# A change to a kernel

A Trainium2 kernel in raw Bass. Each change is traced through the code before it is run; then its result is given, and at the end why.

## The inputs

From the reference program:

~~~python
D_MODEL = 1024
BATCH = 1
SEQ = 256
DEPTH = 1
GRID_W = 64
CTX_LEN = 256
EPS = 1e-6
N_MOD = 6
SGU_WIDTH = 1024
SGU_CHUNK = 128
SGU_GROUPS = 8
SGU_GROUP_DIM = SGU_WIDTH // SGU_GROUPS
GLA_HEADS = 4
GLA_KEY_DIM = D_MODEL // 2
GLA_VAL_DIM = D_MODEL
GLA_HEAD_K = GLA_KEY_DIM // GLA_HEADS
GLA_HEAD_V = GLA_VAL_DIM // GLA_HEADS
GLA_RANK = 16
GLA_GATE_NORMALIZER = 16.0
GLA_CHUNK = 64
D_FF = 2816
CONV_K = 3
IN_SPLITS = (SGU_WIDTH, SGU_WIDTH, GLA_KEY_DIM, GLA_VAL_DIM, D_MODEL, D_MODEL, GLA_KEY_DIM, GLA_VAL_DIM, 2 * GLA_RANK)
D_IN = sum(IN_SPLITS)
OFF_KVG = sum(IN_SPLITS[:6])
DEPTH_2 = 2
N_MIXERS = 2
N_META = 16
GDN_HEADS = 8
GDN_HEAD_DIM = 128
GDN_WIDTH = GDN_HEADS * GDN_HEAD_DIM
GDN_CONV = 4
CHUNK = 64
META_PAD = (-N_META) % CHUNK
SC_WIDTH = D_MODEL
SC_CONV = 3
FFN_CONV = 3
N_LAYERS_A = (DEPTH_2 + 1) // 2
N_LAYERS_B = DEPTH_2 // 2
ALPHA = (2.0 * DEPTH_2) ** 0.25
BETA_INIT = (8.0 * DEPTH_2) ** -0.25
LN_EPS = 1e-5
RMS_EPS = 1e-6
L2_EPS = 1e-6
def setup_inputs(seed=0):
    out = dict(first_inputs(seed))
    for name, value in second_inputs(seed + 1).items():
        if name != "x":
            out[name + "_2"] = value
    return out
def setup_inputs(seed=0):
    import zlib
    import numpy as np
    out = dict(_drawn_inputs(seed))
    spreads = {}
    factors = {'c_ctx': 3.712,
     'b_ada': 4.296,
     'sgu_ln_g': 7.745,
     'sgu_ln_b': 64.0,
     'sgu_b': 3.903,
     'gla_b2': 8.0,
     'gla_norm_g': 4.202,
     'ffn_conv_b': 8.0,
     'a_norm_2': 22.965}
    for name, (base, spread) in spreads.items():
        noise = np.random.default_rng([zlib.crc32(name.encode()), seed]).standard_normal(out[name].shape)
        drawn = base * np.exp(spread * noise) if base else spread * noise
        out[name] = __import__('jax').numpy.asarray(drawn.astype(out[name].dtype))
    for name, factor in factors.items():
        out[name] = (out[name] * factor).astype(out[name].dtype)
    return out
~~~

## The kernel

This version passes the check below. Parts that the changes do not touch are left out, as marked.

~~~python
from contextlib import ExitStack
import numpy as np
import concourse.bass as bass
from concourse import mybir
F32 = mybir.dt.float32
F32R = mybir.dt.float32r
I32 = mybir.dt.int32
ALU = mybir.AluOpType
ACT = mybir.ActivationFunctionType
ds = bass.ds
P = 128
D = 1024
KD = D // P
N1 = 256
META = 16
N2 = META + N1
FF = 2816
KF = FF // P
HG, DK, DV = 4, 128, 256
RANK = 16
GC = 64
GRID = 64
HN = 8
ALPHA = 4.0 ** 0.25
SLOTS = 4
UB = 8
CHUNKS = [(0, 128), (128, 128), (256, 16)]
# ... lines 28 to 53 left out
LOG2P = 7
def bass_two_blocks(nc, a, out):
    ctx = ExitStack()
    with ctx:
        base = nc.sbuf_base + (-nc.sbuf_base) % 64
        where = [base]
        def at(name, shape, offset, dt=F32):
            return nc.alloc_sbuf_tensor_at(name, shape, dt, offset=offset)
# ... lines 62 to 71 left out
        area_a = where[0]
        a_hi = sb("a_hi", [P, KD, 2 * N1], F32R)
        a_lo = sb("a_lo", [P, KD, 2 * N1], F32R)
        ident = sb("ident", [P, P])
        averages = sb("averages", [P, 4, P])
        over_d, over_dv, over_dh, ones = (averages[:, i] for i in range(4))
        levels = sb("levels", [P, LOG2P + 1, P])
# ... lines 79 to 86 left out
        eps6 = sb("eps6", [P, 2])
# ... lines 88 to 99 left out
        area_s = where[0]
        sq = sb("sq", [P, KD, N2])
        arena = where[0]
# ... lines 103 to 157 left out
        gbuf = at("gbuf", [P, 2, N2], off + 6528)
        gfull = at("gfull", [P, 2, N2], off + 8704)
        ucv = at("ucv", [P, KD, N2], arena)
        pbuf = at("pbuf", [P, 2, N2], off + 8704)
# ... lines 162 to 170 stand in the diff
        s2 = at("s2", [P, HN, P], arena + 60928)
        sel = at("sel", [HN, HN, P], arena + 65024)
        tok = at("tok", [HN, 10, N2], arena + 69120)
        tokm = at("tokm", [HN, N2], arena + 80000)
        toks = at("toks", [P, 3, 5, HN], arena + 81088)
# ... lines 176 to 178 left out
        wba = at("wba", [P, KD, 2 * HN], arena + 81728)
        pick = at("pick", [P, HN, HN], arena + 82240)
        cb = []
# ... lines 182 to 197 stand in the diff
            cb.append(B)
        vnew2 = at("vnew2", [P, HN, P], area_x)
        banks = [ctx.enter_context(nc.psum_tensor(f"bank{i}", [P, 512], F32)) for i in range(8)]
        def sems(names):
            return [sem(n) for n in names.split()]
        landed = [sem(f"landed{i}") for i in range(SLOTS)]
        hi_ready, lo_ready, unit_used, banks_free = sems("hi_ready lo_ready unit_used banks_free")
        first_in, small_in, w2_in, c_in, ctx_in, x_in, wlr_in = sems("first_in small_in w2_in c_in ctx_in x_in wlr_in")
        sgu_in, h_in, gdn_in, fills = sems("sgu_in h_in gdn_in fills")
        ada_in = sems("ada_in0 ada_in1")
        row_in = sems("row_in0 row_in1 row_in2 row_in3 row_in4 row_in5")
        modrow_ready, mod_flipped = sems("modrow_ready mod_flipped")
        ada_done, mod_taken, gain_ready, row_used, csil_ready, masks_ready = sems(
            "ada_done mod_taken gain_ready row_used csil_ready masks_ready")
        full_ready, xr_ready = sems("full_ready xr_ready")
        act_seq, dve_seq = sems("act_seq dve_seq")
        sq_ready, ms_ready, std_ready, mean_ready, cent_ready, normed = sems(
            "sq_ready ms_ready std_ready mean_ready cent_ready normed")
        split_hi, split_ready = sems("split_hi split_ready")
        w2_ready, w2_split, wlr_ready, wlr_rest, lr_hi, sc_clear = sems("w2_ready w2_split wlr_ready wlr_rest lr_hi sc_clear")
        lr_done, lr_ready, z_done, t_ready, log_ready, decay_ready = sems(
            "lr_done lr_ready z_done t_ready log_ready decay_ready")
        vs_var, vs_std, vn_ready, sgu_done, mixed_used, gated = sems("vs_var vs_std vn_ready sgu_done mixed_used gated")
        diff_ready, exps_ready, kd_ready, ks_ready, qk_ready = sems("diff_ready exps_ready kd_ready ks_ready qk_ready")
        kt_done, kt_ready, sc_done, sc_ready, o_done, o_taken, up_done, st0_ready, st1_ready = sems(
            "kt_done kt_ready sc_done sc_ready o_done o_taken up_done st0_ready st1_ready")
        osq_ready, oms_done, ostd_ready, ob_ready, merged = sems("osq_ready oms_done ostd_ready ob_ready merged")
        conv_seq, conv_done, act_done, glu_done, g_rounded, g_ready = sems(
            "conv_seq conv_done act_done glu_done g_rounded g_ready")
        p_used, u_seq = sems("p_used u_seq")
        conv4_seq, conv4_done, conv4_act = sems("conv4_seq conv4_done conv4_act")
# ... lines 229 to 242 stand in the diff
        whole = (a_hi, a_lo)
        half0 = (a_hi[:, :, 0:N1], a_lo[:, :, 0:N1])
        half1 = (a_hi[:, :, N1:], a_lo[:, :, N1:])
        def out_of(name):
            return TILE0[name] + TILES_OF[name] + 4
# ... lines 248 to 253 stand in the diff
        vnews = [cb[0]["ml0"], cb[1]["ml0"], vnew2]
        def octet(bs, cols, rows):
            per = HN // len(bs)
            return [(slice(per * i, per * i + per),
                     banks[b][0:rows, 0:per * cols].rearrange("p (h m) -> p h m", h=per)) for i, b in enumerate(bs)]
        def quad(bank, cols, rows=None):
# ... lines 260 to 262 left out
        def _(sp):
# ... lines 264 to 288 left out
            u0 = 0
            for name, parts in STREAMS:
# ... lines 291 to 361 left out
                if first * 4 < n:
                    with sp.Fori(first, n // 4) as it:
                        for s in range(SLOTS):
                            sp.wait_ge(lo_ready, it * 4 + (u0 + s - 3))
# ... lines 366 to 372 left out
        def _(pool):
            pool.memset(zeros[:], 0.0).then_inc(fills, 1)
            pool.memset(eps6[:, 0:1], 1e-6).then_inc(fills, 1)
            pool.memset(eps6[:, 1:2], 1e-5).then_inc(fills, 1)
            pool.sem_inc(banks_free, SLOTS)
            pool.sem_inc(u_seq, 2)
            pool.sem_inc(p_used, 2)
# ... lines 380 to 389 left out
            pool.wait_ge(fills, 4)
            for i in range(3):
                for d in range(2):
# ... lines 393 to 409 stand in the diff
                    pool.wait_ge(y_done, STEP[lv - 2, c] + 1)
                pool.tensor_tensor(cb[c][f"ml{lv % 2}"][0:cn], cb[c]["mt"][0:cn],
                                   levels[0:cn, lv, 0:cn].unsqueeze(1).broadcast_to([cn, HN, cn]), ALU.mult) \
# ... lines 413 to 415 left out
        def _(pe):
            mm = nc.tensor.matmul
            def three(dst, pairs):
                n = 0
                last = 3 * len(pairs) - 1
# ... lines 421 to 425 left out
            def gather(to, t):
                bank, src, n, ready, base = to
# ... lines 428 to 431 left out
            def gather_last(to, done):
                bank, src, n, ready, base = to
# ... lines 434 to 437 left out
            def lin(name, n, ops, split=None, to=None, its=None, tiles=None):
                u0, t0 = UNIT0[name], TILE0[name]
                if to:
                    gather_first(to)
                def tile(it, s):
                    pe.wait_ge(lo_ready, it * 4 + (u0 + s + 1))
                    pe.wait_ge(banks_free, it * 4 + (t0 + s + 1))
                    m = 0
                    for k in range(KD):
                        if s == 0 and split is not None:
                            pe.wait_ge(split_ready, 8 * split + k + 1)
                        for w_, x_ in ((w_hi, ops[0]), (w_hi, ops[1]), (w_lo, ops[0])):
                            ins = mm(banks[s][:, 0:n], w_[:, s, k], x_[:, k, 0:n], start=(m == 0), stop=(m == 3 * KD - 1))
                            m += 1
                    ins.then_inc(unit_used, 1)
                    if to and s >= 2:
                        for i in ((0, 1), (2,))[s - 2]:
                            gather(to, it * 4 + i)
                if tiles:
                    for t in range(*tiles):
                        tile(t // SLOTS, t % SLOTS)
                    return
                with pe.Fori(*(its or (0, TILES_OF[name] // 4))) as it:
                    for s in range(SLOTS):
                        tile(it, s)
            def lin_tokens(name, tiles, pair=None):
                u0, t0 = UNIT0[name], TILE0[name]
                def two(it, s):
                    pe.wait_ge(lo_ready, it * 4 + (u0 + s + 2))
                    pe.wait_ge(banks_free, it * 4 + (t0 + s + 2))
                    for t in range(tiles):
                        dst = banks[s + t * 2 // tiles][:, 256 * (t % (tiles // 2)):][:, 0:256] \
                            .rearrange("p (u m) -> p u m", u=2)
                        tk = slice(t * P, t * P + P)
# ... lines 472 to 484 left out
            def down(i, n, to):
                name = f"down{i}"
                u0, t0 = UNIT0[name], TILE0[name]
# ... lines 488 to 599 left out
            def outputs():
# ... lines 601 to 603 left out
                for blk in range(2):
                    for hh in range(HG):
                        for half in range(2):
                            c0, col = ((hh % 2) * 2 + half) * P, hh * DV + half * P
# ... lines 608 to 661 left out
            lin("a_in", N2, whole, S_H, its=(0, 6))
            pe.wait_ge(gdn_in, 96)
            for j in range(2):
                for k in range(KD):
# ... lines 666 to 715 stand in the diff
                    for i in range(heads.stop - heads.start):
                        ins = nc.tensor.transpose(dst[:, i], cb[c][src][0:cn, heads.start + i], ident[0:cn, 0:cn])
                ins.then_inc(dst_sem, 1)
            def wait_flip(n):
# ... lines 720 to 726 stand in the diff
                before = {c: STEP[lv - 1, c] if lv > 1 else None for c in now}
                for c in now:
                    cn, B, i = CHUNKS[c][1], cb[c], STEP[lv, c]
# ... lines 730 to 739 left out
                for c in now:
                    cn, B, i = CHUNKS[c][1], cb[c], STEP[lv, c]
# ... lines 742 to 752 left out
            def w_t(c):
                cn, B = CHUNKS[c][1], cb[c]
# ... lines 755 to 761 left out
            for c, (c0, cn) in enumerate(CHUNKS):
                B, tk = cb[c], slice(c0, c0 + cn)
# ... lines 764 to 767 left out
                for heads, dst in octet((0, 1), P, cn):
                    for i in range(4):
                        hh = heads.start + i
                        ins = mm(dst[:, i], B["uu"][0:cn, hh], B["vb"][0:cn, hh], start=True, stop=(c == 0))
                        if c:
                            ins = mm(dst[:, i], B["tt"][:, hh], s2[:, hh], start=False, stop=True)
# ... lines 774 to 779 stand in the diff
                    pe.wait_ge(ov_taken, c)
                if c < 2:
                    for heads, dst in octet((6, 7), P, P):
                        for i in range(4):
                            hh = heads.start + i
                            ins = mm(dst[:, i], B["kdc"][0:cn, hh], vnew[0:cn, hh], start=True, stop=True)
                for heads, dst in octet((2, 3), cn, P):
                    for i in range(4):
                        hh = heads.start + i
                        ins = mm(dst[:, i], vnew[0:cn, hh], B["qkd"][0:cn, hh], start=True, stop=(c == 0))
# ... lines 790 to 804 stand in the diff
            down(1, N2, mean("down1"))
            ln_norm(LN0 + 1)
            lin("b_cx", N2, whole, S_LN1)
            lin("b_b", N2, whole)
            lin("b_out", N2, (u_hi, u_lo), S_U, mean("b_out"))
# ... lines 810 to 814 left out
        def _(act):
            act_n = [0]
            def link(ins):
                act_n[0] += 1
                ins.then_inc(act_seq, 1)
                act.wait_ge(act_seq, act_n[0])
            def fn(out_, in_, f, **kw):
                return nc.scalar.activation(out_, in_, f, **kw)
            def round_unit(u, s):
                act.wait_ge(landed[s], u * 4 + 16 - 4 * s)
                fn(w_hi[:, s], w_raw[:, s], ACT.Copy).then_inc(hi_ready, 1)
            def lin(name, evac, its=None, after=None):
                u0 = UNIT0[name]
                with act.Fori(*(its or (0, TILES_OF[name] // 4))) as it:
                    for s in range(SLOTS):
                        act.wait_ge(unit_used, it * 4 + (u0 + s + 1))
                        if evac is not None:
                            evac(it * 4 + s, s)
                        round_unit(it * 4 + (u0 + s + 4), s)
                        if after is not None:
                            after(it * 4 + s)
            def down(i, after=None):
                u0 = UNIT0[f"down{i}"]
# ... lines 838 to 852 left out
            def split(i, dst, src, ready, count, shift=None):
                for k in range(KD):
                    act.wait_ge(ready, count + k + 1)
                    if shift is None:
                        ins = fn(dst[:, k], src[:, k], ACT.Copy)
                    else:
                        ins = fn(dst[:, k], src[:, k], ACT.Identity, bias=shift(k))
                    ins.then_inc(split_hi, 1)
            def a_of(n):
                return a_hi[:, :, 0:n]
# ... lines 863 to 869 left out
            def root(i, n, e):
                act.wait_ge(ms_ready, i + 1)
                c0, bank = (N1, 4) if i == RMS_CTX else (0, 5)
# ... lines 873 to 913 left out
            def units(name, evac, a_, b_):
                u0 = UNIT0[name]
                for u in range(a_, b_):
                    act.wait_ge(unit_used, u0 + u + 1)
                    evac(u, u % SLOTS)
                    round_unit(u0 + u + 4, u % SLOTS)
# ... lines 920 to 1002 left out
            for b in range(2):
                act.wait_ge(oms_done, b + 1)
                fn(orstd[:, 2 * b:2 * b + 2], banks[4 + b][:, :].rearrange("p (h t) -> p h t", h=2), ACT.Sqrt,
                   bias=eps6[:, 0:1]).then_inc(ostd_ready, 1)
# ... lines 1007 to 1020 left out
            def ffn(i, n, f, w_center, bias):
                name = f"up{i}"
                u0, j0 = UNIT0[name], KF * i
# ... lines 1024 to 1027 left out
                def tiles(it, first):
# ... lines 1029 to 1057 left out
            u0 = UNIT0["a_in"]
            def qkv_tiles(it, first):
                for s in range(SLOTS):
                    act.wait_ge(unit_used, it * 4 + (u0 + s + 1))
                    if not first:
                        act.wait_ge(conv4_act, it * 4 + (s - 3))
                    fn(conva[:, s], banks[s][:, 0:N2], ACT.Copy)
                    fn(convc[:, s], banks[s][:, 0:N2], ACT.Copy, scale=pv[:, ds(it * 4 + (PV["a_conv"] + 3 * 24 + s), 1)]) \
                        .then_inc(banks_free, 1)
                    round_unit(it * 4 + (u0 + s + 4), s)
            def qkv_activate(it):
                for s in range(SLOTS):
                    act.wait_ge(conv4_done, it * 4 + (s + 1))
                    fn(qkv[:, ds(it * 4 + s, 1)], convc[:, s].unsqueeze(1), ACT.Silu).then_inc(conv4_act, 1)
            nc.scalar.preload_act_table(ACT.Silu)
            qkv_tiles(0, True)
# ... lines 1074 to 1083 stand in the diff
            fn(tok[:, 1], banks[7][0:HN, 0:N2], ACT.Identity, bias=hb[:, 1:2]).then_inc(tok_act, 1)
            fn(hb[:, 2:3], hb[:, 0:1], ACT.Exp).then_inc(tok_act, 1)
            act.wait_ge(tok_act, 2)
# ... lines 1087 to 1114 stand in the diff
                heads, src = octet(INV[c][1], cn, cn)[0]
                fn(cb[c][dst][0:cn, heads], src, ACT.Copy).then_inc(u_ready_act, 1)
            for c in range(3):
                flipped(c, "tt", c)
            for lv in range(1, LOG2P):
                now = [c for c in range(3) if (lv, c) in STEP]
                for c in now:
                    cn = CHUNKS[c][1]
                    act.wait_ge(y_done, STEP[lv, c] + 1)
                    _, src = octet((INV[c][0],), cn // 2, cn)[0]
# ... lines 1125 to 1130 stand in the diff
                fn(vnews[c][0:cn, heads], src, ACT.Copy).then_inc(vnew_act, 1)
                if c < 2:
                    cn1 = CHUNKS[c + 1][1]
                    act.wait_ge(wt_done, c + 1)
# ... lines 1135 to 1149 stand in the diff
                    act.wait_ge(cent_ready, 8 * (i - LN0) + k + 1)
                    fn(sq[:, k], h[:, k], ACT.Square).then_inc(sq_ready, 1)
                root(i, N2, 1)
            ln(LN0)
# ... lines 1154 to 1158 left out
            u0 = UNIT0["b_cx"]
            with act.Fori(0, 4) as it:
                for s in range(SLOTS):
                    act.wait_ge(unit_used, it * 4 + (u0 + s + 1))
                    act.wait_ge(p_used, it * 2 + (s // 2 + 1))
                    fn((abuf if s % 2 == 0 else vbuf)[:, s // 2], banks[s][:, 0:N2], ACT.Copy).then_inc(banks_free, 1)
                    round_unit(it * 4 + (u0 + s + 4), s)
            def round_u(t):
                act.wait_ge(banks_free, t + (TILE0["b_b"] + 5))
                fn(u_hi[:, ds(t, 1)], ucv[:, ds(t, 1)], ACT.Copy).then_inc(split_hi, 1)
# ... lines 1169 to 1177 left out
        def _(dve):
            v = nc.vector
            dve_n = [0]
            def link(ins):
                dve_n[0] += 1
                ins.then_inc(dve_seq, 1)
                dve.wait_ge(dve_seq, dve_n[0])
            def lanes(ap, k):
                return ap.unsqueeze(1).broadcast_to([ap.shape[0], k, ap.shape[-1]])
            def col(name, i):
                return pv[:, PV[name] + i:PV[name] + i + 1]
            def remainder(i, k, ops, src, shift=None):
                dve.wait_ge(split_hi, k + (8 * i + 1))
                tile = ds(k, 1)
                hi, lo = ops[0][:, tile].bitcast(F32), ops[1][:, tile]
                if shift is None:
                    ins = v.tensor_tensor(lo, src, hi, ALU.subtract)
                else:
                    ins = v.scalar_tensor_tensor(lo, src, shift, hi, ALU.add, ALU.subtract)
                ins.then_inc(split_ready, 1)
            def whole_of(n):
                return (a_hi[:, :, 0:n], a_lo[:, :, 0:n])
# ... lines 1200 to 1238 left out
            mid, last = slice(2 * RANK, 4 * RANK), slice(4 * RANK, 6 * RANK)
# ... lines 1240 to 1389 left out
            def lin(name, take):
                u0 = UNIT0[name]
                with dve.Fori(0, TILES_OF[name] // 4) as it:
                    for s in range(SLOTS):
                        dve.wait_ge(unit_used, it * 4 + (u0 + s + 1))
                        take(it * 4 + s, s)
# ... lines 1396 to 1423 left out
            def ffn(i, n, taps):
                t0, j0, nt = TILE0[f"up{i}"], KF * i, len(taps)
                c0 = conv_links[0]
# ... lines 1427 to 1467 left out
            with dve.Fori(0, 6) as it:
                for m in range(3):
                    for s in range(SLOTS):
                        if m == 0:
                            dve.wait_ge(banks_free, it * 4 + (t0 + s + 5))
# ... lines 1473 to 1486 left out
            for ci, (c0, cn) in enumerate(CHUNKS):
                ins = v.tensor_copy(glast[:, ci:ci + 1], tok[:, 1, c0 + cn - 1:c0 + cn])
            link(ins)
            for ci, (c0, cn) in enumerate(CHUNKS):
                ins = v.tensor_scalar(tok[:, 3, c0:c0 + cn], tok[:, 1, c0:c0 + cn], glast[:, ci:ci + 1], -1.0,
# ... lines 1492 to 1550 stand in the diff
                cn = CHUNKS[c][1]
                dve.wait_ge(ut_done, n_ + 1)
                heads, src = octet(INV[c][1], cn, cn)[1]
                v.tensor_copy(cb[c][dst][0:cn, heads], src).then_inc(u_ready_dve, 1)
            for c in range(3):
                flipped(c, "tt", c)
            for lv in range(1, LOG2P):
                now = [c for c in range(3) if (lv, c) in STEP]
                for c in now:
                    cn = CHUNKS[c][1]
                    dve.wait_ge(ty_done, STEP[lv, c] + 1)
                    _, src = octet((INV[c][0],), cn // 2, cn)[0]
                    tt = firsts(cb[c]["tt"][0:cn], lv)
                    v.tensor_tensor(tt, tt, src.rearrange("p h (n b) -> p h n b", b=2 ** lv), ALU.subtract) \
# ... lines 1565 to 1570 stand in the diff
                v.tensor_copy(vnews[c][0:cn, heads], src).then_inc(vnew_dve, 1)
                if c == 2:
                    break
# ... lines 1574 to 1577 left out
                else:
                    decay = glb[:, :, c:c + 1].broadcast_to([P, HN, P])
                    link(v.tensor_tensor(s2[:], s2[:], decay, ALU.mult))
# ... lines 1581 to 1597 stand in the diff
            def ln(i, split, gains, shifts, first):
                j = i - LN0
                dve.wait_ge(mean_ready, j + 1)
                for k in range(KD):
                    v.tensor_tensor(h[:, k], h[:, k], banks[4][:, 0:N2], ALU.subtract).then_inc(cent_ready, 1)
# ... lines 1603 to 1621 left out
            with dve.Fori(0, 4) as it:
                for p in range(2):
                    dve.wait_ge(banks_free, it * 4 + (t0 + 2 * p + 6))
# ... lines 1625 to 1659 left out
def _layout(i):
# ... lines 1661 to 1664 left out
    tiles = {"w_u": 8, "w_vs": 8, "w_q": 4, "w_r": 8, "w_ga": 8, "w_gb": 8, "w_k": 4, "w_v": 8}
# ... lines 1666 to 1668 left out
    pair = [t for j in range(KF) for t in (j, KF + j)]
    parts["up0"] = _units(f(i["ffn_w_up"])[0], pair)
    a_in = f(i["a_w_in_2"])[0]
# ... lines 1672 to 1729 left out
~~~

## The check

Each version is built for the chip and then run in the instruction-level simulator with its race detector on. The run must end, and the outputs must be finite and agree with the reference within bounds. A version can fail by a data race, a semaphore race, a deadlock, NaN or inf, wrong values, a read of memory that it has not written, or a refusal by the build. The simulator fills memory that was never written with NaN and refuses most reads of bytes that still belong to an earlier tile. The race detector takes semaphore waits and drains, with what follows from them, as order. Queue order serves between TensorE's matmuls and transposes, except in the row-tile case below; on another engine it does not order a compute instruction's write after an earlier compute instruction's read, whatever the distance. It also counts as data races, when nothing orders them, two engines on one PSUM bank and 32-partition quadrant, reads included; two matmuls from different row tiles of one tiling mode into one bank and quadrant; and two Pool instructions in which different Q7 cores both read or both write the same 16 partitions, the cores being counted from each operand's start partition. A wait on an engine's compute instruction covers its earlier compute instructions. Most reads of SBUF or PSUM bytes last written under another tensor's name are refused, padding included.

## Change 1, to the kernel above

~~~diff
--- before.py
+++ after.py
@@ -162,9 +162,10 @@
         u_hi = at("u_hi", [P, KD, N2], arena + 8704, F32R)
         u_lo = at("u_lo", [P, KD, N2], arena + 17408, F32R)
         qkv = at("qkv", [P, 24, N2], arena)
-        kb = at("kb", [P, HN, N2], arena + 26112)
+        ksq = at("ksq", [P, HN, N2], arena + 26112)
         qg = at("qg", [P, HN, N2], arena + 34816)
         sz = at("sz", [P, HN, N2], arena + 43520)
+        osq2 = at("osq2", [P, HN, N2], arena)
         convc = at("convc", [P, 4, N2], arena + 43520)
         on = at("on", [P, HN, N2], arena + 52224)
         conva = at("conva", [P, 4, N2], arena + 52224)
@@ -182,16 +183,19 @@
         for c, (_, cn) in enumerate(CHUNKS):
             B = {}
             if c < 2:
-                for i, n in enumerate(("kbeg", "kdc", "vb", "mt")):
-                    B[n] = at(f"{n}{c}", [P, HN, P], area_a + 16384 * c + 4096 * i)
+                places = [(area_s, area_s + 4096, area_a + 8192, arena + 30208),
+                          [area_a + 16384 + 4096 * i for i in range(4)]][c]
+                for n, o_ in zip(("kbeg", "kdc", "vb", "mt"), places):
+                    B[n] = at(f"{n}{c}", [P, HN, P], o_)
+                B["uu"] = at(f"uu_{c}", [P, HN, P], (arena + 26112, area_a + 12288)[c])
                 B["qkd"] = at(f"qkd{c}", [P, HN, P], area_x + 4096 * c)
-                for i, n in enumerate(("tt", "uu", "ml0", "ml1")):
-                    B[n] = at(f"{n}_{c}", [P, HN, P], arena + 16384 * c + 4096 * i)
+                for i, n in enumerate(("tt", "ml0", "ml1")):
+                    B[n] = at(f"{n}_{c}", [P, HN, P], arena + 12288 * c + 4096 * i)
                 B["dd"] = at(f"dd{c}", [P, HN, P], arena + 52224 + 4096 * c)
                 B["yy"] = at(f"yy{c}", [P, HN, P // 2], arena + 52224 + 2048 * c)
             else:
-                B["kbeg"] = at("kbeg2", [P, HN, P], area_s)
-                B["vb"] = at("vb2", [P, HN, P], area_s + 4096)
+                B["kbeg"] = at("kbeg2", [P, HN, P], area_a)
+                B["vb"] = at("vb2", [P, HN, P], area_a + 4096)
                 for i, n in enumerate(("mt", "qkd", "tt", "uu", "ml0", "ml1", "dd")):
                     B[n] = at(f"{n}_2", [P, HN, cn], area_c + 512 * i)
                 B["yy"] = at("yy2", [P, HN, cn // 2], area_c + 3584)
@@ -229,14 +233,14 @@
         ba_done, tok_act, gcum_ready, tok_ready, tokx_done, toks_ready = sems(
             "ba_done tok_act gcum_ready tok_ready tokx_done toks_ready")
         qsq_ready, qss_done, qstd_ready, bc_done, bc_used = sems("qsq_ready qss_done qstd_ready bc_done bc_used")
-        pre_done, pre_used, dcy_used, dcy_exp, mt_ready, uu_init = sems(
-            "pre_done pre_used dcy_used dcy_exp mt_ready uu_init")
+        pre_done, pre_used, dcy_exp, vb_ready, uu_pool, uu_dve = sems(
+            "pre_done pre_used dcy_exp vb_ready uu_pool uu_dve")
         ml_ready, y_done, y_ready, ty_done, ty_used, ut_done = sems("ml_ready y_done y_ready ty_done ty_used ut_done")
         u_ready_act, u_ready_dve, vnew_act, vnew_dve = sems("u_ready_act u_ready_dve vnew_act vnew_dve")
         wt_done, wt_ready, vn_done, ov_done, ov_taken, s2_ready = sems(
             "wt_done wt_ready vn_done ov_done ov_taken s2_ready")
-        onorm_sq, onorm_done, onorm_std, onorm_r, ob2_done, on_used, sz_ready = sems(
-            "onorm_sq onorm_done onorm_std onorm_r ob2_done on_used sz_ready")
+        onorm_sq, onorm_done, onorm_ms, onorm_std, onorm_r, ob2_done, on_used, sz_ready = sems(
+            "onorm_sq onorm_done onorm_ms onorm_std onorm_r ob2_done on_used sz_ready")
         out_ready, stored = sems("out_ready stored")
         RMS_CTX, RMS_X, RMS_F, RMS_END, LN0 = 0, 1, 2, 3, 4
         S_X, S_GU, S_O, S_MERGED, S_F, S_H, S_ON, S_LN0, S_LN1, S_U, S_LN2 = range(11)
@@ -248,6 +252,10 @@
         STEPS = [(lv, c) for lv in range(1, LOG2P) for c, (_, cn) in enumerate(CHUNKS) if 2 ** lv < cn]
         STEP = {step: i for i, step in enumerate(STEPS)}
         FLIPS = list(range(len(CHUNKS))) + [c for _, c in STEPS]
+        G_ROWS, K_TOK, K_K, K_Q, V_TOK = range(5)
+        def stage_banks(c, stage):
+            b = 4 + 2 * ((5 * c + stage) % 2)
+            return (b, b + 1)
         INV = [(0, (1, 2)), (3, (4, 5)), (6, (7,))]
         def firsts(ap, lv):
             return ap.rearrange("p h (n two b) -> p h n two b", two=2, b=2 ** lv)[:, :, :, 0]
@@ -393,17 +401,13 @@
                     r0 = 2 * RANK * i + RANK * d
                     pool.dma_start(w2[r0:r0 + RANK, d], a["gla_w2"][d]).then_inc(w2_in, 16)
             remainders(SLOTS, ahead)
-            for c, (_, cn) in enumerate(CHUNKS):
-                B = cb[c]
-                uu, mt = B["uu"][0:cn], B["mt"][0:cn]
-                pool.wait_ge(mt_ready, c + 1)
-                if c < 2:
-                    pool.wait_ge(pre_used, 15)
-                pool.tensor_tensor(uu, mt, levels[0:cn, 0, 0:cn].unsqueeze(1).broadcast_to([cn, HN, cn]), ALU.mult) \
-                    .then_inc(uu_init, 1)
-                pool.wait_ge(uu_init, 2 * c + 1)
-                pool.tensor_tensor(uu, ident[0:cn, 0:cn].unsqueeze(1).broadcast_to([cn, HN, cn]), uu, ALU.subtract) \
-                    .then_inc(uu_init, 1)
+            uu, mt = cb[0]["uu"][:], cb[0]["mt"][:]
+            pool.wait_ge(pre_used, K_K + 1)
+            pool.tensor_tensor(uu, mt, levels[:, 0].unsqueeze(1).broadcast_to([P, HN, P]), ALU.mult).then_inc(uu_pool, 1)
+            pool.wait_ge(uu_pool, 1)
+            pool.tensor_tensor(uu, ident[:].unsqueeze(1).broadcast_to([P, HN, P]), uu, ALU.subtract).then_inc(uu_pool, 1)
+            pool.wait_ge(pre_used, 12)
+            pool.wait_ge(vb_ready, 3)
             for i, (lv, c) in enumerate(STEPS):
                 cn = CHUNKS[c][1]
                 if lv > 2:
@@ -666,50 +670,56 @@
                     ins = mm(banks[6 + j][0:HN, 0:N2], wba[:, k, j * HN:(j + 1) * HN], h[:, k],
                              start=(k == 0), stop=(k == KD - 1))
                 ins.then_inc(ba_done, 1)
-            lin("a_in", N2, whole, its=(6, 8))
-            pe.wait_ge(qsq_ready, 2)
-            for j, src in enumerate((sq, kb)):
+            def head_rows(bank, src, n0, n1, done):
                 for hh in range(HN):
-                    ins = mm(banks[4 + j][0:HN, 0:N2], pick[:, hh], src[:, hh], start=(hh == 0), stop=(hh == HN - 1))
-                ins.then_inc(qss_done, 1)
+                    ins = mm(banks[bank][0:HN, n0:n1], pick[:, hh], src[:, hh, n0:n1], start=(hh == 0), stop=(hh == HN - 1))
+                ins.then_inc(done, 1)
+            pe.wait_ge(qsq_ready, 1)
+            head_rows(4, ksq, 0, N2, qss_done)
+            lin("a_in", N2, whole, tiles=(24, 28))
             pe.wait_ge(tok_ready, 1)
             for ci, (c0, cn) in enumerate(CHUNKS):
-                for j, r in enumerate((0, 1, 4, 3, 7)):
+                for j, r in enumerate((7, 1, 2, 3, 8)):
                     ins = nc.tensor.transpose(banks[6][0:cn, (5 * ci + j) * HN:(5 * ci + j + 1) * HN],
                                               tok[:, r, c0:c0 + cn], ident[0:HN, 0:HN])
             ins.then_inc(tokx_done, 1)
             for hh in range(HN):
                 ins = mm(banks[7][:, 3 * hh:3 * hh + 3], sel[:, hh], glast[:, 0:3], start=True, stop=True)
             ins.then_inc(tokx_done, 1)
-            for i in range(3 * HN):
-                j, hh = divmod(i, HN)
-                if i >= 4:
-                    pe.wait_ge(bc_used, i - 3)
-                mm(banks[i % 4][:, 0:N2], sel[:, hh], tok[:, (9, 8, 6)[j]], start=True, stop=True).then_inc(bc_done, 1)
-            pe.wait_ge(toks_ready, 2)
-            n = 0
-            for ci, (c0, cn) in enumerate(CHUNKS):
+            pe.wait_ge(qsq_ready, 2)
+            head_rows(5, sq, 0, N2, qss_done)
+            for hh in range(HN):
+                if hh < 4:
+                    pe.wait_ge(*((qstd_ready, 1), (qstd_ready, 2), (toks_ready, 1), (toks_ready, 2))[hh])
+                else:
+                    pe.wait_ge(bc_used, hh - 3)
+                mm(banks[4 + hh % 4][:, 0:N2], sel[:, hh], tok[:, 2], start=True, stop=True).then_inc(bc_done, 1)
+            pe.wait_ge(bc_used, HN)
+            for c, (c0, cn) in enumerate(CHUNKS):
                 tk = slice(c0, c0 + cn)
                 for stage in range(5):
-                    if n < 4:
-                        pe.wait_ge(bc_used, 24)
-                    else:
-                        pe.wait_ge(pre_used, n - 3)
-                    pair = (2 * (n % 4), 2 * (n % 4) + 1)
-                    width = P if stage in (1, 2) else cn
-                    for heads, dst in octet(pair, width, cn):
+                    if 5 * c + stage >= 2:
+                        last_c, last = divmod(5 * c + stage - 2, 5)
+                        if last == V_TOK:
+                            pe.wait_ge(vb_ready, last_c + 1)
+                        else:
+                            pe.wait_ge(pre_used, 4 * last_c + last + 1)
+                    for heads, dst in octet(stage_banks(c, stage), P if stage in (K_TOK, V_TOK) else cn, cn):
                         for i in range(4):
                             hh = heads.start + i
-                            if stage == 0:
+                            if stage == G_ROWS:
                                 ins = mm(dst[:, i], sel[:, hh, 0:cn], tok[:, 1, tk], start=True, stop=True)
-                            elif stage in (1, 2):
-                                ins = nc.tensor.transpose(dst[:, i], qkv[:, 8 * stage + hh, tk], ident[:])
+                            elif stage in (K_TOK, V_TOK):
+                                ins = nc.tensor.transpose(dst[:, i], qkv[:, (8 if stage == K_TOK else 16) + hh, tk], ident[:])
                             else:
-                                src = kb if stage == 3 else qkv
-                                ins = mm(dst[:, i], qkv[:, 8 + hh, tk], src[:, hh, tk], start=True, stop=True)
+                                ins = mm(dst[:, i], qkv[:, 8 + hh, tk], qkv[:, (8 if stage == K_K else 0) + hh, tk],
+                                         start=True, stop=True)
                     ins.then_inc(pre_done, 1)
-                    n += 1
-            pe.wait_ge(pre_used, 15)
+                    if c == 0 and stage < 4:
+                        lin("a_in", N2, whole, tiles=(28 + stage, 29 + stage))
+            pe.wait_ge(pre_used, 12)
+            pe.wait_ge(vb_ready, 3)
+            pe.wait_ge(banks_free, out_of("a_in"))
             def flip(c, src, dst_sem):
                 cn = CHUNKS[c][1]
                 for heads, dst in octet(INV[c][1], cn, cn):
@@ -720,7 +730,10 @@
                 pe.wait_ge(u_ready_act, n + 1)
                 pe.wait_ge(u_ready_dve, sum(c < 2 for c in FLIPS[:n + 1]))
             for c in range(3):
-                pe.wait_ge(uu_init, 2 * c + 2)
+                if c == 0:
+                    pe.wait_ge(uu_pool, 2)
+                else:
+                    pe.wait_ge(uu_dve, 2 * c)
                 flip(c, "uu", ut_done)
             for lv in range(1, LOG2P):
                 now = [c for c in range(3) if (lv, c) in STEP]
@@ -774,6 +787,9 @@
                 ins.then_inc(vn_done, 1)
                 if c < 2:
                     w_t(c + 1)
+                if c == 2:
+                    pe.wait_ge(onorm_sq, 2)
+                    head_rows(4, osq2, 0, N1, onorm_done)
                 pe.wait_ge(vnew_act, c + 1)
                 pe.wait_ge(vnew_dve, c + 1)
                 if c:
@@ -790,15 +806,20 @@
                         if c:
                             ins = mm(dst[:, i], s2[:, hh], qg[:, hh, tk], start=False, stop=True)
                 ins.then_inc(ov_done, 1)
-            pe.wait_ge(onorm_sq, 1)
+            pe.wait_ge(onorm_sq, 3)
+            head_rows(5, osq2, N1, N2, onorm_done)
+            pe.wait_ge(onorm_r, 1)
+            for i in range(4):
+                if i >= 2:
+                    pe.wait_ge(on_used, i - 1)
+                for j in range(2):
+                    ins = mm(banks[6 + i % 2][:, j * N1:(j + 1) * N1], sel[:, 2 * i + j], tok[:, 5, 0:N1], start=True, stop=True)
+                ins.then_inc(ob2_done, 1)
+            pe.wait_ge(onorm_r, 2)
+            pe.wait_ge(ov_taken, 3)
             for hh in range(HN):
-                ins = mm(banks[4][0:HN, 0:N2], pick[:, hh], sq[:, hh], start=(hh == 0), stop=(hh == HN - 1))
-            ins.then_inc(onorm_done, 1)
-            pe.wait_ge(onorm_r, 1)
-            for hh in range(HN):
-                if hh >= 3:
-                    pe.wait_ge(on_used, hh - 2)
-                mm(banks[5 + hh % 3][:, 0:N2], sel[:, hh], tok[:, 5], start=True, stop=True).then_inc(ob2_done, 1)
+                ins = mm(banks[3][:, 16 * hh:16 * hh + 16], sel[:, hh], tok[:, 5, N1:N2], start=True, stop=True)
+            ins.then_inc(ob2_done, 1)
             lin("a_out", N2, whole, S_ON, mean("a_out"))
             ln_norm(LN0)
             lin("up1", N2, whole, S_LN0)
@@ -1074,10 +1095,9 @@
             with act.Fori(1, 6) as it:
                 qkv_activate(it - 1)
                 qkv_tiles(it, False)
+            fn(ksq[:], qkv[:, 8:16], ACT.Square).then_inc(qsq_ready, 1)
             qkv_activate(5)
-            act.wait_ge(conv4_act, 24)
             fn(sq[:], qkv[:, 0:8], ACT.Square).then_inc(qsq_ready, 1)
-            fn(kb[:], qkv[:, 8:16], ACT.Square).then_inc(qsq_ready, 1)
             act.wait_ge(gdn_in, 96)
             act.wait_ge(ba_done, 2)
             fn(tok[:, 0], banks[6][0:HN, 0:N2], ACT.Sigmoid).then_inc(tok_act, 1)
@@ -1087,28 +1107,48 @@
             link(fn(tok[:, 5], tok[:, 1], ACT.Abs))
             link(fn(tok[:, 5], tok[:, 5], ACT.Exp, scale=-1.0))
             fn(tok[:, 5], tok[:, 5], ACT.Ln, bias=1.0).then_inc(tok_act, 1)
+            def evac_z(t, s):
+                fn(sz[:, t - 24], banks[s][:, 0:N2], ACT.Copy).then_inc(banks_free, 1)
+            def length(j):
+                act.wait_ge(qss_done, j + 1)
+                fn(tok[:, 7 - j], banks[4 + j][0:HN, 0:N2], ACT.Sqrt, bias=eps6[0:HN, 0:1]).then_inc(qstd_ready, 1)
+            act.wait_ge(conv4_act, 24)
+            length(0)
+            units("a_in", evac_z, 24, 25)
             act.wait_ge(gcum_ready, 1)
             fn(tok[:, 2], tok[:, 1], ACT.Exp).then_inc(tok_act, 1)
             fn(tok[:, 3], tok[:, 3], ACT.Exp).then_inc(tok_act, 1)
             fn(glast[:, 0:3], glast[:, 0:3], ACT.Exp).then_inc(tok_act, 1)
-            with act.Fori(0, 2) as it:
-                for s in range(SLOTS):
-                    act.wait_ge(unit_used, it * 4 + (u0 + 24 + s + 1))
-                    fn(sz[:, ds(it * 4 + s, 1)], banks[s][:, 0:N2].unsqueeze(1), ACT.Silu).then_inc(banks_free, 1)
-                    round_unit(it * 4 + (u0 + 24 + s + 4), s)
-            for j in range(2):
-                act.wait_ge(qss_done, j + 1)
-                fn(tok[:, 6 + j], banks[4 + j][0:HN, 0:N2], ACT.Sqrt, bias=eps6[0:HN, 0:1]).then_inc(qstd_ready, 1)
+            units("a_in", evac_z, 25, 28)
             act.wait_ge(tokx_done, 2)
             for ci, (c0, cn) in enumerate(CHUNKS):
                 ins = fn(toks[0:cn, ci], banks[6][0:cn, ci * 5 * HN:(ci + 1) * 5 * HN]
                          .rearrange("p (j h) -> p j h", j=5), ACT.Copy)
             ins.then_inc(toks_ready, 1)
             fn(glb[:], banks[7][:, 0:3 * HN].rearrange("p (h c) -> p h c", h=HN), ACT.Copy).then_inc(toks_ready, 1)
+            length(1)
             nc.scalar.preload_act_table(ACT.Exp)
-            for c, (_, cn) in enumerate(CHUNKS):
-                act.wait_ge(dcy_used, c + 1)
+            def decays(c):
+                cn = CHUNKS[c][1]
+                act.wait_ge(pre_used, 4 * c + G_ROWS + 1)
                 fn(cb[c]["dd"][0:cn], cb[c]["dd"][0:cn], ACT.Exp).then_inc(dcy_exp, 1)
+            def values(c):
+                cn = CHUNKS[c][1]
+                act.wait_ge(pre_done, 5 * c + V_TOK + 1)
+                for heads, src in octet(stage_banks(c, V_TOK), P, cn):
+                    for i in range(4):
+                        hh = heads.start + i
+                        ins = fn(cb[c]["vb"][0:cn, hh], src[:, i], ACT.Identity, scale=toks[0:cn, c, 0, hh:hh + 1])
+                ins.then_inc(vb_ready, 1)
+            units("a_in", evac_z, 28, 29)
+            decays(0)
+            units("a_in", evac_z, 29, 32)
+            for c in range(3):
+                if c:
+                    decays(c)
+                values(c)
+            act.wait_ge(banks_free, out_of("a_in"))
+            fn(sz[:], sz[:], ACT.Silu).then_inc(sz_ready, 1)
             def flipped(c, dst, n):
                 cn = CHUNKS[c][1]
                 act.wait_ge(ut_done, n + 1)
@@ -1125,6 +1165,10 @@
                     fn(cb[c]["yy"][0:cn], src, ACT.Copy).then_inc(y_ready, 1)
                 for c in now:
                     flipped(c, "uu", 3 + STEP[lv, c])
+            def norm_root(j, tk):
+                act.wait_ge(onorm_ms, j + 1)
+                fn(tok[:, 5, tk], tok[:, 5, tk], ACT.Sqrt, bias=eps6[0:HN, 0:1], scale=1 / P).then_inc(onorm_std, 1)
+            nc.scalar.preload_act_table(ACT.Sqrt)
             for c, (c0, cn) in enumerate(CHUNKS):
                 act.wait_ge(vn_done, c + 1)
                 heads, src = octet((0, 1), P, cn)[0]
@@ -1135,15 +1179,18 @@
                     for heads, src in octet((4, 5), cn1, P):
                         ins = fn(cb[c + 1]["tt"][:, heads], src, ACT.Copy, scale=-1.0)
                     ins.then_inc(wt_ready, 1)
+                if c == 2:
+                    norm_root(0, slice(0, N1))
                 act.wait_ge(ov_done, c + 1)
                 for heads, src in octet((2, 3), cn, P):
                     ins = fn(on[:, heads, c0:c0 + cn], src, ACT.Copy)
                 ins.then_inc(ov_taken, 1)
-            act.wait_ge(ov_taken, 3)
-            fn(sq[:], on[:], ACT.Square).then_inc(onorm_sq, 1)
-            act.wait_ge(onorm_done, 1)
-            fn(tok[:, 5], banks[4][0:HN, 0:N2], ACT.Sqrt, bias=eps6[0:HN, 0:1], scale=1 / P).then_inc(onorm_std, 1)
-            split(S_ON, a_of(N2), on, on_used, 0)
+                act.wait_ge(ov_taken, c + 1)
+                fn(osq2[:, :, c0:c0 + cn], on[:, :, c0:c0 + cn], ACT.Square).then_inc(onorm_sq, 1)
+            norm_root(1, slice(N1, N2))
+            act.wait_ge(on_used, 5)
+            for k in range(KD):
+                fn(a_hi[:, k, 0:N2], on[:, k], ACT.Copy).then_inc(split_hi, 1)
             lin("a_out", None)
             def ln(i):
                 for k in range(KD):
@@ -1492,59 +1539,56 @@
                                       ALU.subtract, ALU.mult)
             ins.then_inc(gcum_ready, 1)
             dve.wait_ge(tok_act, 7)
-            link(v.tensor_tensor(tok[:, 4], tok[:, 0], tok[:, 2], ALU.mult))
-            dve.wait_ge(qstd_ready, 2)
-            link(v.reciprocal(tok[:, 6:8], tok[:, 6:8]))
-            link(v.tensor_scalar(tok[:, 6], tok[:, 6], 128 ** -0.5, None, ALU.mult))
-            for dst, a_, b_ in ((8, 7, 0), (9, 6, 2), (4, 4, 7), (3, 3, 7)):
-                ins = v.tensor_tensor(tok[:, dst], tok[:, a_], tok[:, b_], ALU.mult)
-            ins.then_inc(tok_ready, 1)
-            for i in range(3 * HN):
-                j, hh = divmod(i, HN)
-                dve.wait_ge(bc_done, i + 1)
-                dst, src = ((qg[:, hh], qkv[:, hh]), (kb[:, hh], qkv[:, 8 + hh]), (qkv[:, hh], qkv[:, hh]))[j]
-                v.tensor_tensor(dst, src, banks[i % 4][:, 0:N2], ALU.mult).then_inc(bc_used, 1)
+            dve.wait_ge(qstd_ready, 1)
+            link(v.reciprocal(tok[:, 8], tok[:, 7]))
+            link(v.tensor_tensor(tok[:, 8], tok[:, 8], tok[:, 8], ALU.mult))
+            link(v.tensor_tensor(tok[:, 8], tok[:, 8], tok[:, 0], ALU.mult))
+            v.tensor_tensor(tok[:, 3], tok[:, 3], tok[:, 8], ALU.mult).then_inc(tok_ready, 1)
+            for hh in range(HN):
+                dve.wait_ge(bc_done, hh + 1)
+                if hh == 0:
+                    dve.wait_ge(conv4_act, 24)
+                v.tensor_tensor(qg[:, hh], qkv[:, hh], banks[4 + hh % 4][:, 0:N2], ALU.mult).then_inc(bc_used, 1)
             dve.wait_ge(toks_ready, 2)
-            n = 0
             for c, (_, cn) in enumerate(CHUNKS):
                 B = cb[c]
-                def per_token(j, heads, n_):
+                dd = B["dd"][0:cn]
+                def staged(stage, width):
+                    dve.wait_ge(pre_done, 5 * c + stage + 1)
+                    return octet(stage_banks(c, stage), width, cn)
+                def each_head(stage):
+                    return [(h0.start + i, src[:, i]) for h0, src in staged(stage, cn) for i in range(4)]
+                def per_token(j, hh):
+                    return toks[0:cn, c, j, hh:hh + 1]
+                def per_tokens(j, heads, n_):
                     return toks[0:cn, c, j, heads].unsqueeze(2).broadcast_to([cn, heads.stop - heads.start, n_])
-                def pair(n_, width):
-                    return octet((2 * (n_ % 4), 2 * (n_ % 4) + 1), width, cn)
-                dd = B["dd"][0:cn]
-                dve.wait_ge(pre_done, n + 1)
-                for heads, src in pair(n, cn):
-                    ins = v.tensor_tensor(dd[:, heads], src, per_token(1, heads, cn), ALU.subtract)
+                for hh, src in each_head(G_ROWS):
+                    ins = v.scalar_tensor_tensor(dd[:, hh], src, per_token(1, hh), levels[0:cn, LOG2P, 0:cn],
+                                                 ALU.subtract, ALU.add)
                 ins.then_inc(pre_used, 1)
-                dve.wait_ge(pre_used, n + 1)
-                v.tensor_tensor(dd, dd, levels[0:cn, LOG2P, 0:cn].unsqueeze(1).broadcast_to([cn, HN, cn]), ALU.add) \
-                    .then_inc(dcy_used, 1)
-                dve.wait_ge(pre_done, n + 2)
-                for heads, src in pair(n + 1, P):
+                for heads, src in staged(K_TOK, P):
                     if c < 2:
-                        v.tensor_tensor(B["kdc"][0:cn, heads], src, per_token(3, heads, P), ALU.mult)
-                    ins = v.tensor_tensor(B["kbeg"][0:cn, heads], src, per_token(2, heads, P), ALU.mult)
-                ins.then_inc(pre_used, 1)
-                dve.wait_ge(pre_done, n + 3)
-                for heads, src in pair(n + 2, P):
-                    ins = v.tensor_tensor(B["vb"][0:cn, heads], src, per_token(0, heads, P), ALU.mult)
+                        v.tensor_tensor(B["kdc"][0:cn, heads], src, per_tokens(3, heads, P), ALU.mult)
+                    ins = v.tensor_tensor(B["kbeg"][0:cn, heads], src, per_tokens(2, heads, P), ALU.mult)
                 ins.then_inc(pre_used, 1)
                 dve.wait_ge(dcy_exp, c + 1)
-                link(v.tensor_tensor(dd, dd, per_token(4, slice(0, HN), cn), ALU.mult))
-                dve.wait_ge(pre_done, n + 4)
-                for heads, src in pair(n + 3, cn):
-                    ins = v.tensor_tensor(B["mt"][0:cn, heads], src, dd[:, heads], ALU.mult)
-                ins.then_inc(mt_ready, 1)
-                dve.wait_ge(mt_ready, c + 1)
-                dve.sem_inc(pre_used, 1)
-                dve.wait_ge(pre_done, n + 5)
-                for heads, src in pair(n + 4, cn):
-                    ins = v.tensor_tensor(B["qkd"][0:cn, heads], src, dd[:, heads], ALU.mult)
-                ins.then_inc(pre_used, 1)
-                n += 5
-            dve.wait_ge(banks_free, out_of("a_in"))
-            v.tensor_scalar(sz[:], sz[:], col("a_norm", 0), None, ALU.mult).then_inc(sz_ready, 1)
+                for stage, dst in ((K_K, "mt"), (K_Q, "qkd")):
+                    for hh, src in each_head(stage):
+                        ins = v.scalar_tensor_tensor(B[dst][0:cn, hh], src, per_token(4, hh), dd[:, hh], ALU.mult, ALU.mult)
+                    ins.then_inc(pre_used, 1)
+            for c in (1, 2):
+                cn = CHUNKS[c][1]
+                uu, mt = cb[c]["uu"][0:cn], cb[c]["mt"][0:cn]
+                dve.wait_ge(pre_used, 4 * c + K_K + 1)
+                v.tensor_tensor(uu, mt, levels[0:cn, 0, 0:cn].unsqueeze(1).broadcast_to([cn, HN, cn]), ALU.mult) \
+                    .then_inc(uu_dve, 1)
+                dve.wait_ge(uu_dve, 2 * c - 1)
+                v.tensor_tensor(uu, ident[0:cn, 0:cn].unsqueeze(1).broadcast_to([cn, HN, cn]), uu, ALU.subtract) \
+                    .then_inc(uu_dve, 1)
+            dve.wait_ge(qstd_ready, 2)
+            link(v.reciprocal(tok[:, 6], tok[:, 6]))
+            link(v.tensor_scalar(tok[:, 6], tok[:, 6], 128 ** -0.5, None, ALU.mult))
+            link(v.tensor_tensor(tok[:, 9], tok[:, 6], tok[:, 6], ALU.mult))
             def flipped(c, dst, n_):
                 if c == 2:
                     return
@@ -1565,6 +1609,10 @@
                         .then_inc(ty_used, 1)
                 for c in now:
                     flipped(c, "uu", 3 + STEP[lv, c])
+            def gated_outputs(chunks, tk):
+                dve.wait_ge(onorm_sq, chunks)
+                dve.wait_ge(sz_ready, 1)
+                link(v.scalar_tensor_tensor(on[:, :, tk], on[:, :, tk], col("a_norm", 0), sz[:, :, tk], ALU.mult, ALU.mult))
             for c, (_, cn) in enumerate(CHUNKS):
                 dve.wait_ge(vn_done, c + 1)
                 heads, src = octet((0, 1), P, cn)[1]
@@ -1581,17 +1629,27 @@
                     for heads, src in octet((6, 7), P, P):
                         ins = v.tensor_tensor(s2[:, heads], s2[:, heads], src, ALU.add)
                 ins.then_inc(s2_ready, 1)
-            dve.wait_ge(onorm_sq, 1)
-            dve.wait_ge(sz_ready, 1)
-            link(v.tensor_tensor(on[:], on[:], sz[:], ALU.mult))
-            dve.wait_ge(onorm_std, 1)
-            v.reciprocal(tok[:, 5], tok[:, 5]).then_inc(onorm_r, 1)
-            for hh in range(HN):
-                dve.wait_ge(ob2_done, hh + 1)
-                v.tensor_tensor(on[:, hh], on[:, hh], banks[5 + hh % 3][:, 0:N2], ALU.mult).then_inc(on_used, 1)
-                if hh:
-                    remainder(S_ON, hh - 1, whole_of(N2), on[:, hh - 1:hh])
-            remainder(S_ON, HN - 1, whole_of(N2), on[:, HN - 1:])
+                if c == 1:
+                    gated_outputs(2, slice(0, N1))
+            def factor(j, tk):
+                dve.wait_ge(onorm_done, j + 1)
+                v.tensor_tensor(tok[:, 5, tk], banks[4 + j][0:HN, tk], tok[:, 9, tk], ALU.mult).then_inc(onorm_ms, 1)
+                dve.wait_ge(onorm_std, j + 1)
+                link(v.reciprocal(tok[:, 5, tk], tok[:, 5, tk]))
+                v.tensor_tensor(tok[:, 5, tk], tok[:, 5, tk], tok[:, 6, tk], ALU.mult).then_inc(onorm_r, 1)
+            factor(0, slice(0, N1))
+            factor(1, slice(N1, N2))
+            gated_outputs(3, slice(N1, N2))
+            for i in range(4):
+                dve.wait_ge(ob2_done, i + 1)
+                two = on[:, 2 * i:2 * i + 2, 0:N1]
+                v.tensor_tensor(two, two, banks[6 + i % 2][:, :].rearrange("p (h t) -> p h t", h=2), ALU.mult) \
+                    .then_inc(on_used, 1)
+            dve.wait_ge(ob2_done, 5)
+            v.tensor_tensor(on[:, :, N1:], on[:, :, N1:], banks[3][:, 0:HN * 16].rearrange("p (h t) -> p h t", h=HN),
+                            ALU.mult).then_inc(on_used, 1)
+            for k in range(KD):
+                remainder(S_ON, k, whole_of(N2), on[:, k:k + 1])
             def add_to_h(t, s):
                 v.scalar_tensor_tensor(h[:, ds(t, 1)], h[:, ds(t, 1)], ALPHA, banks[s][:, 0:N2].unsqueeze(1), ALU.mult,
                                        ALU.add).then_inc(banks_free, 1)
~~~

### Trace

Step 1. The diff, in order.
- Buffers: `kb` becomes `ksq`, and `osq2` is added at arena+0. Chunk buffers move: kbeg0/kdc0 to area_s, vb0 to area_a+8192, uu0/mt0 to arena+26112/30208, uu1 to area_a+12288, tt/ml0/ml1 to arena+12288c, and kbeg2/vb2 to area_a.
- Semaphores: `vb_ready`, `uu_pool`, `uu_dve` and `onorm_ms` come in; `dcy_used`, `mt_ready` and `uu_init` go. `stage_banks` alternates (4,5) and (6,7).
- Pool: it initialises only uu0.
- PE: `ksq` sums go to bank 4 before a_in tiles 24..27; new tok rows are transposed; `qg` broadcasts use banks 4..7; tiles 28..31 sit between chunk-0 stages; output sums are split over banks 4/5, broadcasts over 6/7/3.
- ACT: early Square, raw z evacuation, `decays`, `values`, one Silu, squares per chunk.
- DVE: unscaled k and q, fused masks, uu1/uu2, the split output norm.

Step 2. Is the early Square on `qkv[:, 8:16]` ordered? At it=5, s=3 `act.wait_ge(conv4_act, it * 4 + (s - 3))` asks 20, which covers tiles 0..19. `ksq` takes 8*272*4 = 8704 bytes, arena 26112..34816, just after qkv (24*1088 = 26112). PE waits `qsq_ready, 1`. sq is squared from `qkv[:, 0:8]`, which the wait for 20 covers too. Ordered.

Step 3. z and convc share arena+43520. `evac_z` for tile 24 overwrites convc[0]. ACT's reads of convc ended at conv4_act 24, waited before `length(0)`; DVE's writes ended at conv4_done 24. dd0 overlaps conva, which DVE reads; DVE waits `conv4_act, 24` at hh == 0, and that follows its conv work. Safe.

Step 4. Are banks 4..7 reused safely around the broadcasts? Bank 4 held k sums (qstd_ready 1), bank 5 q sums (qstd_ready 2), bank 6 toks (toks_ready 1), bank 7 glb (toks_ready 2). The tuple for hh 0..3 names exactly those. hh=4 waits bc_used 1, hh=7 waits 4. The stages then wait bc_used 8. Bank 6 was read by the Sigmoid; the transposes wait `tok_ready`, which comes after tok_act 7.

Step 5. Stage pacing, n = 5c+stage. n=2 waits pre_used 1, n=3 waits 2, n=4 waits 3, n=5 gives (0,3), so 4, n=6 gives (0,4), so vb_ready 1, n=7 gives (1,0), so 5. n=14 gives (2,2), so 11. DVE increments four times per chunk, 12 in all, and ACT three vb_ready. The constants agree.

Step 6. Can that ring deadlock? PE: stage 0, tile 28, stage 1, tile 29, stage 2 (pre_used 1), tile 30, stage 3 (pre_used 2), tile 31, stage 4 (pre_used 3). ACT: evacuate 28, `decays(0)` (pre_used 1), evacuate 29..31, `values(0)` (pre_done 5). DVE reaches pre_used 2 alone and pre_used 3 after dcy_exp 1, which needs only tile 28 and pre_used 1. In chunk 1, n=6 waits vb_ready 1, already reachable; n=9 waits pre_used 7, needing dcy_exp 2, issued after `values(0)`. No cycle. Tile 28's unit is rounded by `units(...,24,25)` as u+4, and its bank 0 is freed by the same call. Earlier, `length(1)` needs qss_done 2, which PE issues after tok_ready, and tok_ready needs only qstd_ready 1 and ACT's exps, issued before. Also free.

Step 7. Overwriting of a_hi and a_lo while a_in still runs. kbeg0/kdc0 are in area_s (8192 of 8704 bytes) and are written after pre_done 2, which follows `head_rows(5, sq...)` in PE order. vb0 lies in a_hi, but ACT writes it after unit_used of tile 31. kbeg1 and kdc1 lie in a_lo and need pre_done 7, after tile 31. uu1, kbeg2 and vb2 come later. mt0 and uu0 reuse ksq bytes after PE has read them. Every one is ordered.

Step 8. tt/ml at arena 0..24576 lie over qkv. Pool waits pre_used 12 and vb_ready 3; PE waits both before flipping; ACT and DVE write tt behind ut_done. uu0 has uu_pool 2, uu1 has uu_dve 2, uu2 has uu_dve 4. DVE's read of mt waits `pre_used, 4 * c + K_K + 1`.

Step 9. Does the algebra survive? Before: L[j,i] = β_j r_j (k_j·k_i) r_i e, with r = 1/|k|. Now: L'[j,i] = (k_j·k_i) e r_i² β_i. With D = βr, L = D L' D⁻¹, so u = D (I+L')⁻¹ (|k| v − e^g k S). The toks row order (7,1,2,3,8) gives vb = |k|v, kbeg = e^g k, kdc = e^(last−g) r²β k, and qkd carries r²β. These match, since vnew is u/D. toks column 4 is indexed by the row token i in both mt and qkd. Nothing divides by β.

Step 10. q stays raw, so output = r_q·raw. tok9 = tok6², the mean square is bank*tok9/P, and the factor is tok6/sqrt(.+eps). `length` writes tok7 from k and tok6 from q. Gain and silu(z) enter after squaring, as `osq2` reads `on` before `gated_outputs`, held by onorm_sq 2 or 3. Values agree. Whether the left-out cumulative sum uses tok7 as scratch is not printed.

Step 11. `osq2` covers arena 0..8704, so it lies over vnew0 (ml0_0, 4096..8192). For c=0, ACT writes it after ov_done 1, which comes after both PE reads of vnew0. vnew1 is at 16384 and vnew2 in area_x. PE reads columns 0:256 at c == 2 after onorm_sq 2, and the rest after 3; all were written under that name.

Step 12. The tail. PE at c=2: vn_done 3, `head_rows(4)`, then vnew waits. ACT at c=2: vnew copy, then `norm_root(0)` waits onorm_ms 1; DVE breaks out and `factor(0)` supplies it from onorm_done 1. PE needs only vnew_act 3 and vnew_dve 3, both already issued. ov_done 3 follows. Factor 1 uses columns 256:272 of bank 5 on both sides. Bank 4 was last read by ACT for wt, whose result the c=2 vn matmul consumes; its wait is among left-out lines.

Step 13. Broadcasts: i=2 waits on_used 1 and i=3 waits 2 for banks 6/7; bank 3 waits ov_taken 3. ACT splits after on_used 5, and the remainders wait split_hi; `lin("a_out")` waits split_ready, a DVE increment behind DVE's read of bank 3. Each bank holds one accumulating group at a time.

Step 14. Operands: `scalar_tensor_tensor` has one PSUM input and SBUF partners at partition 0; Identity takes a [cn,1] scale; Pool touches SBUF only. The same-engine chains on tok3, tok5, tok6 and tok8 are linked or go round through ACT. These are legal.

Step 15. No fault was found. The riskiest new access is ACT's `osq2` write over vnew0, closed by `act.wait_ge(ov_done, c + 1)`; next is vb0 inside a_hi, closed by `units("a_in", evac_z, 29, 32)`. The remaining doubt lies in unprinted lines. The forecast is a pass.

Verdict before the run: it passes the check (chance of passing: 85 in 100).

### Result

The version passed the check.

## Why change 1 passed

A near version failed with a data race:

~~~text
RaceCondition: Single-core race (core 0)
WRITE(kdc0_156) without proper synchronization with prior op READ(a_hi_52) which is PE instruction #4768, but this WRITE is only synchronized with PE instructions through #4761.
Prior Instruction I-3929 :  PE Matmult out=[dt.float32@bank1_set:[[512, 128], [1, 272]]] in=[dt.float32r@a_hi_52_set+1024:[[4096, 128], [1, 272]], dt.float32r@w_hi_50_set+1280:[[4096, 128], [1, 128]]] start_tensor_calc=False stop_tensor_calc=False tile_size=(128, 128) tile_position=(0, 0) 
[cut]
~~~

From that version to this one:

~~~diff
--- before.py
+++ after.py
@@ -184,15 +184,17 @@
             B = {}
             if c < 2:
-                for i, n in enumerate(("kbeg", "kdc", "vb", "mt")):
-                    B[n] = at(f"{n}{c}", [P, HN, P], area_a + 16384 * c + 4096 * i)
+                places = [(area_s, area_s + 4096, area_a + 8192, arena + 30208),
+                          [area_a + 16384 + 4096 * i for i in range(4)]][c]
+                for n, o_ in zip(("kbeg", "kdc", "vb", "mt"), places):
+                    B[n] = at(f"{n}{c}", [P, HN, P], o_)
+                B["uu"] = at(f"uu_{c}", [P, HN, P], (arena + 26112, area_a + 12288)[c])
                 B["qkd"] = at(f"qkd{c}", [P, HN, P], area_x + 4096 * c)
                 for i, n in enumerate(("tt", "ml0", "ml1")):
                     B[n] = at(f"{n}_{c}", [P, HN, P], arena + 12288 * c + 4096 * i)
-                B["uu"] = at(f"uu_{c}", [P, HN, P], arena + 26112 + 4096 * c)
                 B["dd"] = at(f"dd{c}", [P, HN, P], arena + 52224 + 4096 * c)
                 B["yy"] = at(f"yy{c}", [P, HN, P // 2], arena + 52224 + 2048 * c)
             else:
-                B["kbeg"] = at("kbeg2", [P, HN, P], area_s)
-                B["vb"] = at("vb2", [P, HN, P], area_s + 4096)
+                B["kbeg"] = at("kbeg2", [P, HN, P], area_a)
+                B["vb"] = at("vb2", [P, HN, P], area_a + 4096)
                 for i, n in enumerate(("mt", "qkd", "tt", "uu", "ml0", "ml1", "dd")):
                     B[n] = at(f"{n}_2", [P, HN, cn], area_c + 512 * i)
~~~

The easiest place to break is chunk 0's setup, because PE runs a_in tiles 28..31 between its stages. Those tiles read `a_hi` and `a_lo` while DVE writes the first chunk buffers.

The near version placed `kdc0` at `area_a + 4096`, inside `a_hi`. DVE writes it after `pre_done` 2, the end of stage K_TOK. PE then issues tile 29, which goes to bank 1. The message names that pair: the write of `kdc0` is ordered through PE #4761, and the read of `a_hi` is #4768. Offsets 1024 and 1280 (k = 2, s = 1) make it the tile's seventh matmul, so #4761 is likely the last K_TOK transpose.

Here `places` puts `kbeg0` and `kdc0` in `area_s`, over `sq`, whose last PE reads, `head_rows(5, sq, 0, N2, qss_done)`, precede the stages. `mt0` moves to `arena + 30208`, over `ksq`; at `area_a + 12288` it would have met tiles 30 and 31, since DVE writes it after `pre_done` 3 (not run). `vb0` may stay in `a_hi`, since ACT writes it after `units("a_in", evac_z, 29, 32)`. Chunk 1's buffers in `a_lo` wait for `pre_done` 7 or later, after tile 31.

The check's rule decides: a write to bytes that another engine reads needs order from waits or drains. It comes from the check's text and the message.

On a chip. No chip run of this version is shown, and a pass in the simulator leaves that open.

The trace in hindsight. Step 7 decided it, placing `kbeg0` and `kdc0` in `area_s` and `vb0` behind tile 31.

Step 12 is false where it says "PE needs only vnew_act 3 and vnew_dve 3": at c = 2 PE also meets `pe.wait_ge(ov_taken, c)`, that is 2. ACT has issued that increment before `norm_root(0, slice(0, N1))`, so no cycle follows.

Two doubts rested on left-out lines: step 10's possible use of `tok[:, 7]` as scratch, and step 12's wait for bank 4. The pass shows that neither breaks this check.

To carry over. When matmul tiles are moved in between setup stages, check each buffer that a stage's consumer writes against the operands of the tiles still to be issued: a wait on that stage's semaphore covers only the PE instructions before it.
